# A change to a kernel

A Trainium2 kernel in raw Bass. Each change is traced through the code before it is run; then its result is given, and at the end why.

## The inputs

From the reference program:

~~~python
D_MODEL = 2048
BATCH = 1
SEQ = 256
DEPTH = 2
CHUNK = 64
EPS = 1e-6
M_HEADS = 8
M_DV = D_MODEL // 2 // M_HEADS
M_DK = M_DV // 2
M_CONV = 4
G_HEADS = 4
G_DV = D_MODEL // 2 // G_HEADS
G_DK = G_DV // 2
G_RANK = 16
G_TAU = 16.0
S5_GROUP = 16
S5_GROUPS = D_MODEL // S5_GROUP
S5_STATE = 64
D_FF = ((8 * D_MODEL) // 3 + 127) // 128 * 128
FFN_CONV = 3
M_QK = M_HEADS * M_DK
M_V = M_HEADS * M_DV
G_QK = G_HEADS * G_DK
G_V = G_HEADS * G_DV
SPLITS = (M_QK, M_QK, M_V, M_V, M_HEADS, M_HEADS, G_QK, G_QK, G_V, G_V, G_RANK)
SPLIT_IDX = tuple(np.cumsum(SPLITS)[:-1].tolist())
IN_WIDTH = sum(SPLITS)
MIX_WIDTH = M_V + G_V
N_EVEN = (DEPTH + 1) // 2
N_ODD = DEPTH // 2
kernel_name = "hybrid_mlstm_gla_s5_streaming_encoder"
~~~

The reference program's inputs, by name, type and shape:

~~~text
x: float32 [1, 256, 2048]
norm_mix: float32 [2, 2048]
norm_ffn: float32 [2, 2048]
ffn_w_up: float32 [2, 2048, 11008]
ffn_conv_w: float32 [2, 3, 11008]
ffn_conv_b: float32 [2, 11008]
ffn_w_down: float32 [2, 5504, 2048]
norm_final: float32 [2048]
w_in: float32 [1, 2048, 6176]
m_conv_w: float32 [1, 4, 1024]
m_conv_b: float32 [1, 1024]
m_b_igate: float32 [1, 8]
m_b_fgate: float32 [1, 8]
m_head_norm: float32 [1, 1024]
g_w_gate: float32 [1, 16, 512]
g_b_gate: float32 [1, 512]
g_head_norm: float32 [1, 1024]
w_out: float32 [1, 2048, 2048]
s5_lambda_re: float32 [1, 128, 64]
s5_lambda_im: float32 [1, 128, 64]
s5_log_dt: float32 [1, 128]
s5_b_re: float32 [1, 128, 64, 16]
s5_b_im: float32 [1, 128, 64, 16]
s5_c_re: float32 [1, 128, 16, 64]
s5_c_im: float32 [1, 128, 16, 64]
s5_d: float32 [1, 2048]
s5_w_glu: float32 [1, 2048, 2048]
s5_b_glu: float32 [1, 2048]
~~~

## The kernel

This version passes the check below. Parts that the changes do not touch are left out, as marked.

~~~python
import math
from contextlib import ExitStack, contextmanager
import concourse.bass as bass
from concourse import mybir
P = 128
D = 2048
L = 256
KT = D // P
FF = ((8 * D) // 3 + P - 1) // P * P
FT = FF // P
EPS = 1e-6
M_HEADS, M_DV, M_DK = 8, 128, 64
G_HEADS, G_DV, G_DK, G_RANK, G_TAU = 4, 256, 128, 16, 16.0
HEADS = M_HEADS + G_HEADS
# ... lines 15 to 17 left out
T5 = 4
C5 = L // T5
SLOTS = 4
# ... lines 21 to 38 left out
Q_GLU = Q_DN0 + KT
Q_UP1 = Q_GLU + KT
# ... lines 41 to 44 left out
COLS = {}
# ... lines 46 to 56 left out
        self.eng, self.sem, self.n, self.off = eng, sem, 0, 0
# ... lines 58 to 69 left out
def hybrid_encoder(nc, t, out):
    f32, f32r, i32, u32 = mybir.dt.float32, mybir.dt.float32r, mybir.dt.int32, mybir.dt.uint32
    ACT, ALU = mybir.ActivationFunctionType, mybir.AluOpType
    V, A, G, TE = nc.vector, nc.scalar, nc.gpsimd, nc.tensor
    MUL, ADD, SUB, MAX, MIN = ALU.mult, ALU.add, ALU.subtract, ALU.max, ALU.min
    ctx = ExitStack()
    with ctx:
        def sem(name):
            return ctx.enter_context(nc.semaphore(name))
# ... lines 79 to 83 left out
        s5_rot = nc.dram_tensor("s5_rot", [KT, P, 2, 4 * C5], f32, kind="Internal").ap()
        u_dram = nc.dram_tensor("u_dram", [KT // 2, P, T5 * 2 * C5], f32, kind="Internal").ap()
        y_dram = nc.dram_tensor("y_dram", [4, 4, P, 4 * C5], f32, kind="Internal").ap()
# ... lines 87 to 90 left out
        with ExitStack() as phase:
            def ph(name, shape, dt=f32):
                return phase.enter_context(nc.sbuf_tensor(name, shape, dt))
            bc_in = ph("bc_in", [P, 2, 2, 4, 2, S5_P])
            pt = ph("pt", [P, 2, 4, 2, T5 * S5_P])
            cp = ph("cp", [P, 2, 2, 4, T5 * S5_P])
            bbar = ph("bbar", [P, 2, 4, 2, S5_P])
            k_win = ph("k_win", [P, T5, S5_P, T5])
            pow_in = ph("pow_in", [P, PAIRS, T5, 2])
            us = ph("us", [P, T5, KT, C5])
# ... lines 101 to 110 left out
        ut = sb("ut", [P, 2, 4, L])
        th = sb("th", [P, 2, L])
        lowt = sb("lowt", [P, 2, L])
        sumt = sb("sumt", [P, 2, L])
        tab = sb("tab", [P, 3, 2 * L])
        cgv = sb("cgv", [P, 2, L])
        cg, cv = cgv[:, 0, :], cgv[:, 1, :]
# ... lines 118 to 125 left out
        with ExitStack() as phase:
            gqk = ph("gqk", [P, 2 * G_HEADS, L])
            mqk = ph("mqk", [P, 8, L])
            vals = ph("vals", [P, 2, KT * P])
            gates = ph("gates", [P, KT, L])
            nt = ph("nt", [P, KT, L])
            decay = ph("decay", [P, G_HEADS, L])
            xk = ph("xk", [P, 2, G_HEADS, L])
            at = ph("at", [P, G_HEADS, 3, P])
            masks = ph("masks", [P, 7, P])
            a_t = ph("a_t", [P, 2, M_HEADS])
        with ExitStack() as phase:
            aa = ph("aa", [P, FT, 2, L], f32r)
            ah, al = aa[:, :, 0, :], aa[:, :, 1, :]
        with ExitStack() as phase:
            pad = ph("pad", [P, ROT_FREE, 2, L])
            rot_c = ph("rot_c", [P, PAIRS, C5])
            rot_s = ph("rot_s", [P, PAIRS, C5])
            rot_t = ph("rot_t", [P, 2, PAIRS * C5 // 2])
        with ExitStack() as phase:
            uu = ph("uu", [P, 4, 4, 4, C5])
            yg = ph("yg", [P, 4, 4, 4, C5])
            p_op = ph("p_op", [P, SLOTS, 4 * 2, S5_N])
# ... lines 149 to 155 stand in the diff
        def col(name, j=0, n=P):
            return par[0:n, COLS[name] + j:COLS[name] + j + 1]
        ones_l = ones[:, 0:1].broadcast_to([P, L])
        sq = cgv[:, :, :].rearrange("p a b -> p (a b)")
        flat = ut[:, :, :, :].rearrange("p a b t -> p (a b t)")
# ... lines 161 to 163 left out
        pt_t = ut[:, 0, 0:2, :].rearrange("p a b -> p (a b)")
        bd = th[:, :, :].rearrange("p a b -> p (a b)").rearrange("p (s m d c) -> p s m d c", s=2, m=4, d=2)
        bb = lowt[:, 0, :].rearrange("p (x m c) -> p x m c", x=4, m=4)
        pq_pt = sumt[:, :, :].rearrange("p a (m c r) -> p a m c r", m=4, r=T5)
        pq_cp = cgv[:, :, :].rearrange("p a (m c r) -> p a m c r", m=4, r=T5)
        dd, rss, rr = rstd[0:HEADS, :], sqt_root[0:HEADS, :], ssq[0:HEADS, :]
        glr = cv[0:G_RANK, :]
        wg = nt[0:G_RANK, 0:2, :].rearrange("p a b -> p (a b)")
# ... lines 172 to 184 stand in the diff
        z5 = nt[:, 2:8, :].rearrange("p a b -> p (a b)").rearrange("p (n m) -> p n m", m=PAIRS)
        z = lambda n: z5[:, n, :]
        lam = nt[:, 8, 0:3 * PAIRS].rearrange("p (a m) -> p a m", a=3)
        zv_all = nt[:, 9:16, :].rearrange("p a b -> p (a b)").rearrange("p (n v m) -> p n v m", v=2, m=PAIRS)
        zv = lambda n: zv_all[:, n - 6, :, :]
# ... lines 190 to 220 left out
        rows_done, dd_new, root_rows = sem("rows_done"), sem("dd_new"), sem("root_rows")
        rr_new, rr_bc = sem("rr_new"), sem("rr_bc")
        mix_new, mixh_new, mixl_new = sem("mix_new"), sem("mixh_new"), sem("mixl_new")
        us_new, u_out, uk_new = sem("us_new"), sem("u_out"), sem("uk_new")
        u_in = [sem(f"u_in{x}") for x in range(KT // 2)]
# ... lines 226 to 235 stand in the diff
            for j in js:
                s, first, per = place(b0, n, j)
                a.wait_ge(raw_full[s], 16 * first + 16 * per * i)
                if b0 + j >= RING or not isinstance(i, int):
                    a.wait_ge(block_used, b0 + j - RING + 1 + n * i)
                A.activation(hi[:, s, :], raw[:, s, :], ACT.Copy).then_inc(hi_done, 1)
        def dve_split(v, b0, n, i, js):
            for j in js:
                s, _, _ = place(b0, n, j)
                v.wait_ge(hi_done, b0 + j + 1 + n * i)
                V.tensor_tensor(lo[:, s, :], raw[:, s, :], hi[:, s, :].bitcast(f32),
                                SUB).then_inc(lo_done, 1)
        def pe_tile(p, b0, n, i, j0, q, q_i, blocks, x2, ready):
            bank = acc[q % 2]
# ... lines 250 to 252 left out
            for m, nk in enumerate(blocks):
# ... lines 254 to 256 left out
                for x in range(nk):
                    w = slice(x * P, x * P + P)
                    if k == 0:
                        TE.matmul(bank[:, :], hi[:, s, w], x2[:, k, :, :], start=True, stop=False)
                        last = TE.matmul(bank[:, L:], lo[:, s, w], x2[:, k, 0, :], start=False, stop=False)
                    else:
                        TE.matmul(bank[:, L:], lo[:, s, w], x2[:, k, 0, :], start=False, stop=False)
                        last = TE.matmul(bank[:, :], hi[:, s, w], x2[:, k, :, :], start=False,
                                         stop=k == total - 1)
                    k += 1
                last.then_inc(block_used, 1)
        def low_half(a, q, used, **kw):
            a.wait_ge(block_used, used)
            A.activation(lowt[:, q % 2, :], acc[q % 2][:, L:], ACT.Copy, **kw).then_inc(low_done, 1)
        def joined(v, q, low):
            v.wait_ge(low_done, low)
            return V.tensor_tensor(sumt[:, q % 2, :], acc[q % 2][:, 0:L], lowt[:, q % 2, :], ADD)
        def pool_squares(g, chain, n, q0, new=tile_read):
# ... lines 275 to 284 left out
        def pe_norm(p, n):
            p.wait_ge(ssq_ready, n - 1)
            TE.matmul(pb[5][:, 0:L], ones[:, :], ssq[:, :], start=True, stop=True).then_inc(norm_sum, 1)
        def act_norm(a, n):
            a.wait_ge(norm_sum, n)
            A.activation(sqt_root[:, :], pb[5][:, 0:L], ACT.Sqrt, bias=col("eps"),
                         scale=1.0 / D).then_inc(norm_root, 1)
# ... lines 292 to 294 left out
        def dve_scaled(v, n, gain):
            for q in range(4):
                if q >= 2:
                    v.wait_ge(xl_new, 4 * (n - 1) + q - 1)
                for k in range(4 * q, 4 * q + 4):
                    last = V.scalar_tensor_tensor(ut[:, q % 2, k % 4, :], h[:, k, :], col(gain, k),
                                                  rstd[:, :], MUL, MUL)
                last.then_inc(u_new, 1)
# ... lines 303 to 305 left out
        def dve_low(v, n, q):
            v.wait_ge(xh_new, 4 * (n - 1) + q + 1)
            V.tensor_tensor(xl[:, 4 * q:4 * q + 4, :], ut[:, q % 2, :, :],
                            xh[:, 4 * q:4 * q + 4, :].bitcast(f32), SUB).then_inc(xl_new, 1)
        def act_high(a, n):
            for q in range(4):
                a.wait_ge(u_new, 4 * (n - 1) + q + 1)
                A.activation(xh[:, 4 * q:4 * q + 4, :], ut[:, q % 2, :, :], ACT.Copy).then_inc(xh_new, 1)
        block = ctx.enter_context(nc.Block())
        @block.sync
        def _(sp):
# ... lines 317 to 333 left out
            def fetch_down(name, b0, before=None, start=0):
                w = t[name]
                def pair(i):
                    for m in range(2):
# ... lines 338 to 340 left out
                        for j, nk in enumerate(DOWN_BLOCKS):
# ... lines 342 to 347 left out
            def load_bc(i, s):
# ... lines 349 to 354 left out
                for part, name in enumerate(("s5_b", "s5_c")):
                    sp.dma_start(bc_in[:, s, part, :, :, :].rearrange("p m a n -> p (m a n)"),
# ... lines 357 to 377 left out
            def load_rot(kt):
                s = kt % SLOTS
                if kt >= SLOTS:
                    sp.wait_ge(xo_new, kt - SLOTS + 1)
                sp.dma_start(rot[:, s, :, :, :].rearrange("p a m c -> p a (m c)"),
                             s5_rot[kt, :, :, :]).then_inc(rot_full[s], 16)
            def load_t(kt):
                s = kt % SLOTS
                sp.wait_ge(s5_dma_t, 16 * (kt + 1))
                if kt >= SLOTS:
                    sp.wait_ge(y_done, kt - SLOTS + 1)
                sp.dma_start(t_op[:, s, :, :], s5_t[kt, :, :].rearrange("(m x) (j n) -> (x j) m n", m=4, j=T5)
                             ).then_inc(t_full[s], 16)
            def load_c(kt):
                s = kt % SLOTS
                sp.wait_ge(s5_dma_c[kt % 2], 16 * (kt // 2 + 1))
                if kt >= SLOTS:
                    sp.wait_ge(y_done, kt - SLOTS + 1)
                sp.dma_start(c_op[:, s, :, :].rearrange("p x n -> p (x n)"), s5_c[kt, :, :]).then_inc(c_full[s], 16)
            def store_y(q):
                sp.wait_ge(yg_pair, 2 * q + 2)
                sp.dma_start(y_dram[q, :, :, :].rearrange("m x n -> x m n"),
                             yg[:, q, :, :, :].rearrange("p m k c -> p m (k c)")).then_inc(ys_out[q], 16)
# ... lines 401 to 448 left out
        def _(g):
# ... lines 450 to 468 left out
            for part in TWO_PI:
                chain(G.tensor_scalar(z(12), z(1), -part, None, MUL))
# ... lines 471 to 476 left out
            def cmul(o, x, y, tmp):
# ... lines 478 to 481 left out
                G.tensor_tensor(o[0], o[0], tmp[0], SUB)
# ... lines 483 to 536 left out
            chain(G.tensor_tensor(skip[:, :, :], rtmp[:, 0, 0:S5_P].unsqueeze(1).broadcast_to([P, KT, S5_P]),
                                  par[:, COLS["s5_d"]:COLS["s5_d"] + KT].unsqueeze(2).broadcast_to([P, KT, S5_P]),
# ... lines 539 to 541 left out
            for m in range(8):
# ... lines 543 to 547 left out
                mid = b[:, :, 0, n - 1:n].broadcast_to([P, G_HEADS * L // (2 * n), n])
                G.tensor_tensor(v[:, :, 0, :], mid, b[:, :, 0, :], SUB)
                G.tensor_tensor(v[:, :, 1, :], b[:, :, 1, :], mid, SUB).then_inc(gla_x, 1)
# ... lines 551 to 556 left out
            def turns(n, m0, m1):
                pr = slice(m0, m1)
                w = rot_t[:, :, :].rearrange("p a b -> p (a b)")[:, 0:4 * (m1 - m0) * n].rearrange(
                    "p (x m c) -> p x m c", x=4, c=n)
                gr, gi = (rho[:, 0, part, pr].unsqueeze(2).broadcast_to([P, m1 - m0, n]) for part in range(2))
# ... lines 562 to 566 left out
                G.tensor_tensor(rot_c[:, pr, n:2 * n], w[:, 0], w[:, 1], SUB)
                return G.tensor_tensor(rot_s[:, pr, n:2 * n], w[:, 2], w[:, 3], ADD)
            def next_unit():
# ... lines 570 to 573 left out
                G.tensor_tensor(gr, rtmp[:, 0, :], rtmp[:, 1, :], SUB)
# ... lines 575 to 578 left out
            for part, x in enumerate((rot_c, rot_s)):
                G.tensor_scalar(x[:, :, 1], rho[:, 1, part, :], 1.0, None, MUL)
                ins = G.tensor_scalar(rho[:, 0, part, :], rho[:, 1, part, :], 1.0, None, MUL)
# ... lines 582 to 614 left out
            def input_powers(kt):
# ... lines 616 to 620 left out
                pairs = slice(4 * kt, 4 * kt + 4)
                br, bi = bc_in[:, s, 0, :, 0, :], bc_in[:, s, 0, :, 1, :]
                fr, fi = (coef[:, part, pairs].unsqueeze(2).broadcast_to([P, 4, S5_P]) for part in range(2))
                for x, (b, f) in enumerate(((br, fr), (bi, fi), (br, fi), (bi, fr))):
                    ins = G.tensor_tensor(bb[:, x], b, f, MUL)
                chain(ins)
                G.tensor_tensor(bbar[:, s, :, 0, :], bb[:, 0], bb[:, 1], SUB)
                G.tensor_tensor(bbar[:, s, :, 1, :], bb[:, 2], bb[:, 3], ADD).then_inc(s5_b_new, 1)
                g.wait_ge(s5_b_new, kt + 1)
                for part in range(2):
                    for d in range(2):
                        ins = G.tensor_tensor(
                            pq_pt[:, d], bbar[:, s, :, d, :].unsqueeze(3).broadcast_to([P, 4, S5_P, T5]),
                            pow_in[:, pairs, :, (part + d) % 2].unsqueeze(2).broadcast_to([P, 4, S5_P, T5]), MUL)
                    chain(ins)
                    o = pt[:, s, :, part, :].rearrange("p m (c r) -> p m c r", c=S5_P)
                    ins = G.tensor_tensor(o, pq_pt[:, 0], pq_pt[:, 1], ADD if part else SUB)
                    if part == 0:
# ... lines 639 to 650 left out
                else:
                    chain(ins)
            for kt in range(KT):
                input_powers(kt)
                if kt >= 1:
# ... lines 656 to 672 stand in the diff
        def _(a):
            chain = Chain(a, act_chain)
            for q in range(4):
                a.wait_ge(x_in[q], 16)
                if q >= 2:
                    a.wait_ge(sq_used, q - 1)
                A.activation(ut[:, q % 2, :, :], h[:, 4 * q:4 * q + 4, :], ACT.Square).then_inc(sq_new, 1)
# ... lines 680 to 685 left out
            A.activation(xk[:, 0, :, :], xk[:, 0, :, :], ACT.Exp)
            chain(A.activation(rows[:, 2, :], rows[:, 2, :], ACT.Exp))
            A.activation(xk[:, 0, :, :], xk[:, 0, :, :], ACT.Ln, bias=col("one"))
            A.activation(rows[:, 2, :], rows[:, 2, :], ACT.Ln, bias=col("one", n=M_HEADS)).then_inc(ln_done, 1)
            with a.Fori(0, 4) as i:
                for m in range(2):
                    act_split(a, B_IN + 4, 4, i, range(2 * m, 2 * m + 2))
                    low_half(a, 1 + m, B_IN + 4 + 2 * m + 4 * i,
                             scale=par[:, bass.ds(COLS["gqk_scale"] + 2 * i + m, 1)])
            def tanh_of_conv(i, m):
                a.wait_ge(conv_new, 1 + m + 2 * i)
                A.activation(th[:, m, :], cg[:, :], ACT.Tanh, scale=0.5).then_inc(tanh_done, 1)
# ... lines 698 to 711 left out
            A.activation(exp_m, rows[:, 4, :], ACT.Exp, scale=-1.0).then_inc(em_new, 1)
            for i in range(8):
                act_split(a, B_IN + 36, 4, i, range(2))
                a.wait_ge(gla_x, i + 1)
                A.activation(xk[:, i % 2, :, :], xk[:, i % 2, :, :], ACT.Exp,
                             scale=1.0 / G_TAU).then_inc(gla_e, 1)
                act_split(a, B_IN + 36, 4, i, range(2, 4))
                if i % 2 == 1:
                    g = i // 2
                    a.wait_ge(block_used, B_IN + 34 + V_BLOCKS * (g + 1))
                    A.activation(vals[:, 1, 4 * P * g:4 * P * (g + 1)], (pb[5] if g % 2 == 0 else acc[1])[:, :],
                                 ACT.Copy).then_inc(v_copied, 1)
            def numerators(m):
# ... lines 725 to 727 left out
                if m < M_HEADS:
                    A.activation(nt[:, m, :], pb[4][:, 0:L], ACT.Copy)
                    A.activation(sq[:, 0:L], pb[4][:, 0:L], ACT.Square).then_inc(num_read, 1)
                else:
                    x = 2 * m - M_HEADS
                    A.activation(nt[:, x:x + 2, :], pb[4][:, :].rearrange("p (a b) -> p a b", a=2), ACT.Copy)
                    A.activation(sq, pb[4][:, :], ACT.Square).then_inc(num_read, 1)
            for k in range(16):
# ... lines 736 to 740 left out
                if 0 <= m < M_HEADS:
                    a.wait_ge(xe_new, m + 1)
                    A.activation(xe[:, m % 2, :, :], xe[:, m % 2, :, :], ACT.Exp).then_inc(e_new, 1)
# ... lines 744 to 747 left out
                A.activation(th[:, k % 2, :], sumt[:, (17 + k) % 2, :], ACT.Tanh,
                             scale=0.5).then_inc(tanh_done, 1)
            numerators(HEADS - 1)
            a.wait_ge(dd_new, 1)
            A.activation(rss, rss, ACT.Sqrt, bias=col("eps", n=HEADS),
                         scale=col("inv_dv", n=HEADS)).then_inc(root_rows, 1)
            for k in range(KT):
                a.wait_ge(mix_new, k + 1)
                A.activation(xh[:, k, :], ut[:, 0, k % 4, :], ACT.Copy).then_inc(mixh_new, 1)
            with a.Fori(0, KT // 2) as i:
                act_split(a, B_OUT + LEAD, 4, i, range(4))
            def ffn(b_up, b_dn, q_up, n, layer):
                act_norm(a, n)
                act_high(a, 2 + layer)
                def high(i):
                    a.wait_ge(a_new, layer * FT + i + 1)
                    A.activation(ah[:, bass.ds(i, 1), :], th[:, 1:2, :], ACT.Copy).then_inc(ah_new, 1)
                def up_pair(i, first):
# ... lines 766 to 771 left out
                    A.activation(th[:, 0, :], cg[:, :], ACT.Tanh, scale=0.5).then_inc(tanh_done, 1)
                    low_half(a, q_up + 1, b_up + 4 + 4 * i)
                up_pair(0, True)
                if layer == 0:
# ... lines 776 to 778 left out
                    for part, x in enumerate((rot_c, rot_s)):
                        a.dma_start(s5_rot[:, :, part, :].rearrange("k p n -> p k n"),
# ... lines 781 to 790 left out
                if layer == 0:
# ... lines 792 to 799 left out
                    A.activation(sqt_root[:, 0:C5], pb[5][:, 0:C5], ACT.Sqrt, bias=col("eps"),
                                 scale=1.0 / D).then_inc(norm_root, 1)
# ... lines 802 to 812 left out
            def gained(i, s):
                kt = 2 * i + s
                a.wait_ge(tile_read, Q_DN0 + 1 + kt)
                A.activation(us[:, :, bass.ds(kt, 1), :].squeeze(2),
                             h[:, bass.ds(kt, 1), :].squeeze(1).rearrange("p (c j) -> p j c", j=T5), ACT.Copy,
                             scale=par[:, bass.ds(COLS["g_mix1"] + kt, 1)]).then_inc(us_new, 1)
# ... lines 819 to 824 left out
            def diagonal(i, s):
# ... lines 826 to 829 left out
                for two in range(2):
                    r = slice(S5_N * two, S5_N * (two + 1))
                    ins = A.activation(bd[r, s, :, :, S5_P * two:S5_P * (two + 1)], bbar[r, s, :, :, :], ACT.Copy)
                ins.then_inc(s5_bd_new, 1)
            def store_p_t(i, s):
# ... lines 835 to 839 left out
                A.activation(pt_t, pb[0][:, :], ACT.Copy)
                k = pb[2][:, 0:S5_P * T5].rearrange("p (c r) -> p c r", r=T5)
                for j in range(T5):
                    ins = A.activation(k_win[:, j, :, j:T5], k[:, :, 0:T5 - j], ACT.Copy)
# ... lines 844 to 860 left out
                if not (first and m == 0):
                    store_p_t(*last_kt)
            ffn(B_UP0, B_DN0, Q_UP0, 2, 0)
            def steps_of(kt):
                if kt >= 2:
# ... lines 866 to 900 stand in the diff
            gelu_high(3)
            with a.Fori(0, KT // 4) as i:
                for m in range(4):
# ... lines 904 to 910 stand in the diff
        @block.vector
        def _(v):
            chain = Chain(v, dve_chain)
            LN2 = (0.693359375, -2.12194440e-4)
            v.wait_ge(s5_in, 16)
            chain(V.tensor_scalar(z(0), lam[:, 2, :], -87.3, 88.0, MAX, MIN))
            chain(V.tensor_scalar(z(1), z(0), 1.0 / math.log(2.0), MAGIC, MUL, ADD))
            chain(V.tensor_scalar(z(1), z(1), MAGIC, None, SUB))
            for part in LN2:
                chain(V.scalar_tensor_tensor(z(0), z(1), -part, z(0), MUL, ADD))
# ... lines 921 to 937 left out
            V.tensor_scalar(rows[:, 0, :], acc[0][0:8, 0:L], col("b_i", n=8), None, ADD)
            V.tensor_scalar(rows[:, 1, :], acc[0][32:40, 0:L], col("b_f", n=8), None, ADD)
            V.tensor_scalar(glr, acc[0][64:80, 0:L], 1.0, None, MUL).then_inc(tile_read, 1)
# ... lines 941 to 947 left out
            with v.Fori(0, 4) as i:
                for m in range(2):
                    dve_split(v, B_IN + 4, 4, i, range(2 * m, 2 * m + 2))
                    v.wait_ge(low_done, 1 + m + 2 * i)
                    V.scalar_tensor_tensor(gqk[:, 2 * i + m, :], acc[(1 + m) % 2][:, 0:L],
                                           par[:, bass.ds(COLS["gqk_scale"] + 2 * i + m, 1)],
                                           lowt[:, (1 + m) % 2, :], MUL, ADD).then_inc(tile_read, 1)
            V.memset(neg_m, 0.0)
            v.wait_ge(ln_done, 1)
            V.scalar_tensor_tensor(rows[:, 3, :], rows[:, 1, :], 0.0, rows[:, 2, :], MIN, SUB)
            chain(V.scalar_tensor_tensor(xk[:, 0, :, :], xk[:, 1, :, :], 0.0, xk[:, 0, :, :], MIN, SUB))
# ... lines 959 to 962 left out
            chain(V.tensor_tensor(rows[:, 3, :], rows[:, 0, :], rows[:, 2, :], SUB))
# ... lines 964 to 966 left out
            def conv(q, low, used, o, base, taps):
                joined(v, q, low).then_inc(tile_read, 1)
                v.wait_ge(tile_read, used)
                x = sumt[:, q % 2, :]
# ... lines 971 to 979 left out
            def silu(i, m):
                v.wait_ge(tanh_done, 1 + m + 2 * i)
                chain(V.scalar_tensor_tensor(mqk[:, bass.ds(2 * i + m, 1), :], th[:, m:m + 1, :], 1.0,
                                             cgv[:, 0:1, :], ADD, MUL))
            def conv_tile(i, m):
# ... lines 985 to 989 left out
                conv(9 + m, 9 + m + 2 * i, 10 + m + 2 * i, cg, COLS["mconv"] + 5 * (2 * i + m), 4)
# ... lines 991 to 996 left out
            def value_half(g):
                v.wait_ge(block_used, B_IN + 34 + V_BLOCKS * (g + 1))
                banks = pb[4:6] if g % 2 == 0 else acc
# ... lines 1000 to 1010 left out
            def gla_copy(m):
# ... lines 1012 to 1021 left out
                for x in range(2):
                    ins = V.copy_predicated(at[:, 2 * x:2 * x + 2, 0::2, :],
                                            mask.unsqueeze(1).unsqueeze(1).broadcast_to([P, 2, 2, P]),
# ... lines 1025 to 1054 left out
            for k in range(16):
# ... lines 1056 to 1064 left out
                if k < M_HEADS:
                    V.tensor_scalar(gates[:, k, :], th[:, k % 2, :], 1.0, None, ADD).then_inc(gate_new, 1)
                else:
                    V.scalar_tensor_tensor(gates[:, k, :], th[:, k % 2, :], 1.0, sumt[:, (17 + k) % 2, :],
# ... lines 1069 to 1081 left out
            def mix_low(k):
                v.wait_ge(mixh_new, k + 1)
                V.tensor_tensor(xl[:, k, :], ut[:, 0, k % 4, :], xh[:, k, :].bitcast(f32), SUB).then_inc(mixl_new, 1)
            for k in range(KT):
                v.wait_ge(rr_bc, k + 1)
                gain = col("g_mhead", k) if k < M_HEADS else col("g_ghead", k - M_HEADS)
                chain(V.scalar_tensor_tensor(ut[:, 1, k % 4, :], nt[:, k, :], gain, pb[k % 2][:, 0:L], MUL, MUL))
                V.scalar_tensor_tensor(ut[:, 0, k % 4, :], ut[:, 1, k % 4, :], 0.5, gates[:, k, :],
# ... lines 1090 to 1093 left out
            def residual_tile(i, m, q0, used):
                v.wait_ge(block_used, used)
                chain(V.tensor_tensor(h[:, 2 * i + m, :], acc[(q0 + m) % 2][:, 0:L], h[:, 2 * i + m, :], ADD))
                V.tensor_tensor(h[:, 2 * i + m, :], acc[(q0 + m) % 2][:, L:], h[:, 2 * i + m, :],
# ... lines 1098 to 1102 left out
            def ffn(b_up, b_dn, q_up, q_dn, n, layer, gain):
# ... lines 1104 to 1106 left out
                def product(i):
                    v.wait_ge(tanh_done, 24 + layer * (FT + KT) + 1 + i)
                    chain(V.scalar_tensor_tensor(cg[:, :], th[:, 0, :], 1.0, cg[:, :], ADD, MUL))
                    V.scalar_tensor_tensor(th[:, 1, :], cg[:, :], 0.5, cv[:, :], MUL, MUL).then_inc(a_new, 1)
                def low(i):
                    v.wait_ge(ah_new, layer * FT + 1 + i)
                    V.tensor_tensor(al[:, bass.ds(i, 1), :], th[:, 1:2, :],
                                    ah[:, bass.ds(i, 1), :].bitcast(f32), SUB).then_inc(al_new, 1)
                def up_pair(i, first):
# ... lines 1116 to 1119 left out
                    conv(q_up, n_up + 1 + 2 * i, q_up + 1 + 2 * i, cg, COLS[f"up{layer}"] + 8 * i, 3)
# ... lines 1121 to 1143 left out
            def output_products(i, s, part):
                kt = 2 * i + s
                cr, ci = bc_in[:, s, 1, :, 0, :], bc_in[:, s, 1, :, 1, :]
                for d, (x, y) in enumerate(((cr, 2 * part), (ci, 1 - part))):
                    last = V.tensor_tensor(
                        pq_cp[:, d], x.unsqueeze(3).broadcast_to([P, 4, S5_P, T5]),
                        powers[:, bass.ds(4 * kt, 4), 0:T5, y].unsqueeze(2).broadcast_to([P, 4, S5_P, T5]), MUL)
                last.then_inc(s5_cq_new, 1)
            def output_sum(i, s, part):
                o = cp[:, s, part, :, :].rearrange("p m (c r) -> p m c r", c=S5_P)
                return V.tensor_tensor(o, pq_cp[:, 0], pq_cp[:, 1], SUB)
# ... lines 1155 to 1169 left out
                dve_split(v, B_DN0 + LEAD, 12, i, range(6 * s + 3, 6 * s + 4))
                v.wait_ge(s5_cq_new, 3 * kt + 3)
                output_sum(i, s, 1).then_inc(s5_kt_new, 1)
                dve_split(v, B_DN0 + LEAD, 12, i, range(6 * s + 4, 6 * s + 6))
                residual_tile(i, s, Q_DN0, B_DN0 + 6 * s + 6 + 12 * i)
            ffn(B_UP0, B_DN0, Q_UP0, Q_DN0, 2, 0, "g_ffn0")
            v.wait_ge(block_used, B_GLU)
            V.tensor_scalar(hb_glu[:, :], par[:, COLS["b_glu"]:COLS["b_glu"] + KT], 0.5, None, MUL)
            V.memset(lowt[:, :, :].rearrange("p s (m c) -> p (s m) c", c=C5)[:, :, 0], 0.0).then_inc(x_zero, 1)
            v.wait_ge(norm_root, 3)
            chain(V.reciprocal(rr5, sqt_root[:, 0:C5]))
            def scaled(q, k0, k1):
                for x in range(2 * q + k0 // 2, 2 * q + k1 // 2):
                    v.wait_ge(u_in[x], 16)
                x = uu[:, q, :, k0:k1, :]
                V.tensor_tensor(x, x, rr5.unsqueeze(1).unsqueeze(1).broadcast_to([P, 4, k1 - k0, C5]),
                                MUL).then_inc(uk_new, 1)
            def rotate_in(kt):
                s, o = kt % SLOTS, kt % 2
                v.wait_ge(x_done, kt + 1)
# ... lines 1190 to 1204 stand in the diff
                v.wait_ge(r_new, kt + 1)
# ... lines 1206 to 1231 stand in the diff
                    rotate_in(kt + 1)
                if kt < KT:
# ... lines 1234 to 1243 stand in the diff
            gelu_low(3)
            with chain.loop(0, KT // 4, 4) as i:
                for m in range(4):
                    dve_split(v, B_GLU + LEAD, 8, i, range(2 * m, 2 * m + 2))
                    joined(v, Q_GLU + m, N_GLU + 1 + m + 4 * i).then_inc(tile_read, 1)
                    v.wait_ge(tanh_done, 24 + FT + 1 + m + 4 * i)
                    chain(V.scalar_tensor_tensor(cg[:, :].rearrange("p (j c) -> p j c", j=T5),
# ... lines 1251 to 1257 stand in the diff
            for q in range(4):
                for k in range(4 * q, 4 * q + 4):
                    ins = V.scalar_tensor_tensor(fin[:, k, :], h[:, k, :], col("g_final", k), rstd[:, :], MUL, MUL)
                ins.then_inc(fin_new, 1)
        @block.tensor
        def _(p):
            p.wait_ge(consts_ready, 1)
            for q in range(4):
                p.wait_ge(sq_new, q + 1)
                for k in range(4):
                    last = TE.matmul(pb[5][:, 0:L], ones[:, :], ut[:, q % 2, k, :], start=q == 0 and k == 0,
                                     stop=q == 3 and k == 3)
                last.then_inc(sq_used if q < 3 else norm_sum, 1)
# ... lines 1271 to 1274 left out
            for j in range(2):
                p.wait_ge(lo_done, j + 1)
                u_ready(1)(BT * j + BT)
                for x in range(BT):
                    k, w = BT * j + x, slice(x * P, x * P + P)
                    TE.matmul(acc[0][:, 0:L], hi[:, j, w], xx[:, k, 0, :], start=k == 0, stop=False)
                    TE.matmul(acc[0][:, 0:L], hi[:, j, w], xx[:, k, 1, :], start=False, stop=False)
                    last = TE.matmul(acc[0][:, 0:L], lo[:, j, w], xx[:, k, 0, :], start=False, stop=k == KT - 1)
                last.then_inc(block_used, 1)
            p.wait_ge(gate_in, 16)
            p.wait_ge(tile_read, 1)
            for x in range(G_HEADS):
                last = TE.matmul(pb[x // 2][:, (x % 2) * L:(x % 2) * L + L], wg[:, x * P:(x + 1) * P], glr,
                                 start=True, stop=True)
            last.then_inc(z_done, 1)
# ... lines 1290 to 1294 left out
            def value_blocks(g, js):
                banks = pb[4:6] if g % 2 == 0 else acc
# ... lines 1297 to 1302 left out
                for j in js:
# ... lines 1304 to 1306 left out
                    for x in range(2):
                        k, w = 2 * j + x, slice(x * 4 * P, (x + 1) * 4 * P)
                        for half in range(2):
                            r = slice(half * P, (half + 1) * P)
                            TE.matmul(banks[half][:, :], xh[:, k, r], hi[:, s, w], start=k == 0, stop=False)
                            TE.matmul(banks[half][:, :], xh[:, k, r], lo[:, s, w], start=False, stop=False)
                            last = TE.matmul(banks[half][:, :], xl[:, k, r], hi[:, s, w], start=False,
                                             stop=k == KT - 1)
                    last.then_inc(block_used, 1)
            p.wait_ge(rows_new, 1)
            for half in range(2):
                last = TE.transpose(pb[3][:, half * M_HEADS:(half + 1) * M_HEADS],
                                    rows[:, 3, half * P:(half + 1) * P], ident[0:M_HEADS, 0:M_HEADS])
            last.then_inc(a_turned, 1)
            def gla_level(m):
# ... lines 1322 to 1328 left out
                for x in range(G_HEADS):
                    if m == 0:
                        last = TE.matmul(pb[0][:, x * P:(x + 1) * P], xk[:, 0, x, 0:P], xk[:, 0, x, P:L],
                                         start=True, stop=True)
                        continue
                    for c in range(2):
                        w = slice(c * P, (c + 1) * P)
                        lhs, rhs = (xk[:, s, x, w], xk[:, s, x, w]) if m < 8 else (gqk[:, 4 + x, w], gqk[:, x, w])
                        last = TE.matmul(pb[2 * s + x // 2][:, (x % 2 * 2 + c) * P:(x % 2 * 2 + c + 1) * P],
                                         lhs, rhs, start=True, stop=True)
                last.then_inc(gla_mm, 1)
# ... lines 1340 to 1344 left out
            def scores(m):
                s = m % 2
                r = slice(M_DK * (m % 2), M_DK * (m % 2) + M_DK)
# ... lines 1348 to 1351 left out
                TE.matmul(pb[s][:, 0:L], ident[0:HEADS, m:m + 1].broadcast_to([HEADS, P]), neg_m,
                          start=True, stop=True).then_inc(nm_bc, 1)
                TE.matmul(pb[2 + s][:, 0:L], mqk[r, 4 + m // 2, 0:P], mqk[r, m // 2, :], start=True, stop=True)
                TE.matmul(pb[2 + s][:, L:L + P], mqk[r, 4 + m // 2, P:L], mqk[r, m // 2, P:L],
# ... lines 1356 to 1358 left out
            def squares(m):
                p.wait_ge(num_read, m + 1)
                for e in range(1 if m < M_HEADS else 2):
                    last = TE.matmul(pb[5][0:HEADS, L:], select(m), sq[:, e * L:(e + 1) * L], start=False,
                                     stop=m == HEADS - 1 and e == 1, skip_group_check=True)
                last.then_inc(rows_done, 1)
            def mlstm_head(m):
# ... lines 1366 to 1371 left out
                vs = slice(m * P, (m + 1) * P)
                s0, s1 = st[:, s, 0:2, :].rearrange("p a t -> p (a t)"), st[:, s, 2, :]
                TE.matmul(pb[5][0:HEADS, 0:L], select(m), s0, start=m == 0, stop=m == M_HEADS - 1,
                          skip_group_check=True)
                TE.matmul(pb[5][0:HEADS, P:L], select(m), s1, start=False, stop=m == M_HEADS - 1,
                          skip_group_check=True)
                TE.matmul(pb[4][:, 0:L], vals[:, 0, vs], s0, start=True, stop=True)
                TE.matmul(pb[4][:, P:L], vals[:, 1, vs], s1, start=False, stop=True,
                          skip_group_check=True).then_inc(num_done, 1)
            def gla_head(m):
                squares(M_HEADS + m - 1)
                for e in range(2):
                    vs = slice((M_HEADS + 2 * m + e) * P, (M_HEADS + 2 * m + e + 1) * P)
                    TE.matmul(pb[4][:, e * L:(e + 1) * L], vals[:, 0, vs],
                              at[:, m, 0:2, :].rearrange("p a t -> p (a t)"), start=True, stop=True)
                    last = TE.matmul(pb[4][:, e * L + P:(e + 1) * L], vals[:, 1, vs], at[:, m, 2, :],
                                     start=False, stop=True, skip_group_check=True)
                last.then_inc(num_done, 1)
# ... lines 1390 to 1403 left out
            for k in range(KT):
# ... lines 1405 to 1407 left out
                TE.matmul(pb[k % 2][:, 0:L], ident[0:HEADS, m:m + 1].broadcast_to([HEADS, P]), rr,
# ... lines 1409 to 1428 left out
            halves = [slice(S5_N * two, S5_N * (two + 1)) for two in range(2)]
            def kt_turn(i, s, wait):
# ... lines 1431 to 1436 left out
                for m in range(4):
                    for part in range(2):
                        TE.matmul(pb[2][32 * m:32 * m + 32, 0:T5 * S5_P], bd[:, s, m, part, :],
                                  cp[:, s, part, m, :], start=part == 0, stop=False, skip_group_check=True)
                TE.matmul(pb[2][:, 0:S5_P * T5].rearrange("p (c r) -> p c r", r=T5)[:, :, 0], ident[:, :],
                          skip[:, bass.ds(kt, 1), :].squeeze(1), start=False, stop=True, skip_group_check=True)
                for part in range(2):
                    for m in range(4):
                        for r in halves:
                            x = (4 * part + m) * S5_N
                            last = TE.matmul(pb[0][r, x:x + S5_N], pt[r, s, m, part, :], ident[r, r],
                                             start=True, stop=True)
                last.then_inc(s5_kt_turned, 1)
            ffn(B_UP0, B_DN0, Q_UP0, Q_DN0, 2, 0)
            p.wait_ge(ssq_ready, 2)
            for j in range(T5):
                last = TE.matmul(pb[5][:, 0:C5], steps[:, j, :, :, :].rearrange("p w q r -> p (w q r)"),
                                 ssq[:, :].rearrange("p (c j) -> p j c", j=T5)[:, j], start=j == 0, stop=j == T5 - 1)
            last.then_inc(norm_sum, 1)
            def chunk_states(kt):
# ... lines 1457 to 1468 stand in the diff
            def chunk_outputs(kt):
                s, o, bank = kt % SLOTS, kt % 2, pb[kt // 2 % 2]
                p.wait_ge(t_full[s], 16 * (kt // SLOTS) + 16)
                if o == 0 and kt >= 4:
                    p.wait_ge(yg_pair, kt // 2 - 1)
                cols = [slice(m * 2 * C5 + o * C5, m * 2 * C5 + (o + 1) * C5) for m in range(4)]
                for m in range(4):
                    for r in halves:
                        TE.matmul(bank[r, cols[m]], t_op[r, s, m, :], uu[r, kt // 4, m, kt % 4, :],
                                  start=o == 0 and m == 0, stop=False, skip_group_check=True)
                p.wait_ge(c_full[s], 16 * (kt // SLOTS) + 16)
# ... lines 1480 to 1497 stand in the diff
def _blocks(w, columns):
    import numpy as np
    k, n = w.shape
    w = w.reshape(k // (BT * P), BT, P, columns, P).transpose(3, 0, 2, 1, 4)
# ... lines 1502 to 1505 left out
def lay_out(inp):
# ... lines 1507 to 1550 left out
    def states(x):
        return np.ascontiguousarray(x.reshape(PAIRS, 2 * S5_N, *x.shape[2:]).swapaxes(0, 1))
    dt = np.repeat(f["s5_log_dt"][0][:, None], S5_N, 1)
    arrays["lam"] = np.stack([states(f["s5_lambda_re"][0]), states(f["s5_lambda_im"][0]), states(dt)], 1)
    arrays["s5_b"] = np.stack([states(f["s5_b_re"][0]), states(f["s5_b_im"][0])], 2).reshape(P, -1)
    cre, cim = (f[f"s5_c_{k}"][0].transpose(0, 2, 1) for k in ("re", "im"))
    arrays["s5_c"] = np.stack([states(cre), states(cim)], 2).reshape(P, -1)
# ... lines 1558 to 1573 left out
~~~

## The check

Each version is built for the chip and then run in the instruction-level simulator with its race detector on. The run must end, and the outputs must be finite and agree with the reference within bounds. A version can fail by a data race, a semaphore race, a deadlock, NaN or inf, wrong values, a read of memory that it has not written, or a refusal by the build. The simulator fills memory that was never written with NaN and refuses most reads of bytes that still belong to an earlier tile.

## Change 1, to the kernel above

~~~diff
--- before.py
+++ after.py
@@ -149,7 +149,7 @@
             c_op = ph("c_op", [P, SLOTS, 2 * 4, T5 * S5_P])
             t_op = ph("t_op", [P, SLOTS, 4, T5 * S5_P])
             rot = ph("rot", [P, SLOTS, 2, 4, C5])
-            qq = ph("qq", [P, 2, 3, 4, C5])
+            qq = ph("qq", [P, 2, 2, 4, C5])
         psum = [ctx.enter_context(nc.psum_tensor(f"bank{i}", [P, 512], f32)) for i in range(8)]
         acc = psum[0:2]
         pb = psum[2:8]
@@ -172,13 +172,14 @@
         neg_m, exp_m = sqt[0:HEADS, :], ssq[0:M_HEADS, :]
         fin = uu[:, :, :, :, :].rearrange("p q m k c -> p (q m k c)").rearrange("p (k t) -> p k t", k=KT)
         ych = uu
-        xo = ut[:, :, :, :].rearrange("p s (a b) (m c) -> p s a b m c", a=2, m=4)
-        ta = cgv[:, :, :].rearrange("p a (m c) -> p a m c", m=4)
-        tb = th[:, :, :].rearrange("p a (m c) -> p a m c", m=4)
-        tas, tbs = (ta, tab[:, 0, :].rearrange("p (a m c) -> p a m c", a=2, m=4)), \
-            (tb, tab[:, 1, :].rearrange("p (a m c) -> p a m c", a=2, m=4))
-        gl = (sumt[:, :, :].rearrange("p a b -> p (a b)"), tab[:, 2, :])
-        rdat = lowt[:, :, :].rearrange("p s (m c) -> p s m c", m=4)
+        turned_back = [x.rearrange("p a b -> p (a b)").rearrange("p (a z m c) -> p a z m c", a=2, z=2, m=4)
+                       for x in (ut[:, 0, :, :], tab[:, 1:3, :])]
+        xo = ut[:, 1, :, :].rearrange("p a b -> p (a b)").rearrange("p (s z m c) -> p s z m c", s=2, z=2, m=4)
+        by_cos = (cgv[:, :, :].rearrange("p a (m c) -> p a m c", m=4),
+                  tab[:, 0, :].rearrange("p (a m c) -> p a m c", a=2, m=4))
+        by_sin = [acc[o][:, :].rearrange("p (a m c) -> p a m c", a=2, m=4) for o in range(2)]
+        rdat = pb[5][:, :].rearrange("p (s m c) -> p s m c", s=2, m=4)
+        states = pb[2:5]
         rr5 = rstd[:, 0:C5]
         def tiles(x, q):
             return x[:, 4 * q:4 * q + 4, :].rearrange("p k (j c) -> p j k c", j=T5)
@@ -226,10 +227,10 @@
         p_full, c_full, t_full, rot_full = ([sem(f"{x}_full{s}") for s in range(SLOTS)] for x in ("p", "c", "t", "rot"))
         x_zero = sem("x_zero")
         x_done, x_read, in_new = sem("x_done"), sem("x_read"), sem("in_new")
-        r_new, q_new, neg_new, xo_new = sem("r_new"), sem("q_new"), sem("neg_new"), sem("xo_new")
-        y_done, gl_sq, yg_pair = sem("y_done"), sem("gl_sq"), sem("yg_pair")
+        r_new, q_new, xo_new = sem("r_new"), sem("q_new"), sem("xo_new")
+        y_done, yg_pair = sem("y_done"), sem("yg_pair")
         ys_out, ys_in = ([sem(f"{x}{q}") for q in range(4)] for x in ("ys_out", "ys_in"))
-        gl_t, gl_th, glh_new, gll_new = (sem(n) for n in ("gl_t", "gl_th", "glh_new", "gll_new"))
+        glh_new, gll_new = sem("glh_new"), sem("gll_new")
         def place(b0, n, j):
             return (b0 + j) % RING, (b0 + j) // RING + 1, n // RING
         def act_split(a, b0, n, i, js):
@@ -656,17 +657,21 @@
                     tile_squares(kt - 1)
             tile_squares(KT - 1)
             g.wait_ge(s5_dma_p, 16 * KT)
-            chain(G.memset(ut[:, :, :, :].rearrange("p s a (m c) -> p (s a m) c", c=C5)[:, :, 0], 0.0))
+            chain(G.memset(xo.rearrange("p s z m c -> p (s z m) c")[:, :, 0], 0.0))
             for kt in range(KT):
                 s, o = kt % SLOTS, kt % 2
+                w = turned_back[o]
                 g.wait_ge(q_new, kt + 1)
-                g.wait_ge(neg_new, kt + 1)
+                if kt >= 2:
+                    g.wait_ge(xo_new, kt - 1)
+                for a in range(2):
+                    ins = G.tensor_tensor(w[:, a, :, :, 1:], qq[:, o, :, :, 0:C5 - 1],
+                                          rot[:, s, a, :, 0:C5 - 1].unsqueeze(1).broadcast_to([P, 2, 4, C5 - 1]), MUL)
+                chain(ins)
                 if kt >= 2:
                     g.wait_ge(y_done, kt - 1)
-                for a, q in enumerate((slice(1, 3), slice(0, 2))):
-                    ins = G.tensor_tensor(xo[:, o, a, :, :, 1:], qq[:, o, q, :, 0:C5 - 1],
-                                          rot[:, s, a, :, 0:C5 - 1].unsqueeze(1).broadcast_to([P, 2, 4, C5 - 1]), MUL)
-                ins.then_inc(xo_new, 1)
+                G.tensor_tensor(xo[:, o, 0, :, 1:], w[:, 0, 0, :, 1:], w[:, 1, 1, :, 1:], SUB)
+                G.tensor_tensor(xo[:, o, 1, :, 1:], w[:, 0, 1, :, 1:], w[:, 1, 0, :, 1:], ADD).then_inc(xo_new, 1)
             pool_squares(g, chain, 4, 0, glu_new)
             pool_squares(g, chain, 5, Q_DN1)
         @block.scalar
@@ -866,35 +871,22 @@
                     a.wait_ge(q_new, kt - 1)
                 A.activation(rdat[:, kt % 2, :, 1:], r_step[:, 4 * kt:4 * kt + 4].unsqueeze(2).broadcast_to(
                     [P, 4, C5 - 1]), ACT.Copy).then_inc(r_new, 1)
-            def negative(kt):
-                a.wait_ge(q_new, kt + 1)
-                if kt >= 2:
-                    a.wait_ge(xo_new, kt - 1)
-                A.activation(qq[:, kt % 2, 0, :, :], qq[:, kt % 2, 2, :, :], ACT.Copy, scale=-1.0).then_inc(neg_new, 1)
-            def gelu_square(x):
+            def gelu(x):
                 a.wait_ge(y_done, 2 * x + 2)
-                if x >= 2:
-                    a.wait_ge(yg_pair, x - 1)
-                A.activation(gl[x % 2], pb[x % 2][:, :], ACT.Square).then_inc(gl_sq, 1)
-            def gelu_tanh(x):
-                a.wait_ge(gl_t, x + 1)
-                A.activation(gl[x % 2], gl[x % 2], ACT.Tanh,
-                             scale=0.044715 * math.sqrt(2 / math.pi)).then_inc(gl_th, 1)
+                A.activation(yg[:, x // 2, :, x % 2 * 2:x % 2 * 2 + 2, :],
+                             pb[x % 2][:, :].rearrange("p (m k c) -> p m k c", m=4, k=2),
+                             ACT.Gelu_apprx_tanh).then_inc(yg_pair, 1)
             def gelu_high(q):
                 a.wait_ge(ys_in[q], 16)
                 A.activation(tiles(xh, q), ych[:, q, :, :, :], ACT.Copy).then_inc(glh_new, 1)
             a.wait_ge(x_zero, 1)
             steps_of(0)
             steps_of(1)
-            for kt in range(KT + 3):
-                if kt < KT:
-                    negative(kt)
+            for kt in range(KT + 2):
                 if kt + 2 < KT:
                     steps_of(kt + 2)
                 if kt >= 3 and kt % 2 == 1:
-                    gelu_square((kt - 3) // 2)
-                if kt >= 4 and kt % 2 == 0:
-                    gelu_tanh((kt - 4) // 2)
+                    gelu((kt - 3) // 2)
                 if kt in (10, 14):
                     gelu_high((kt - 10) // 4)
             gelu_high(2)
@@ -904,7 +896,7 @@
                     act_split(a, B_GLU + LEAD, 8, i, range(2 * m, 2 * m + 2))
                     low_half(a, Q_GLU + m, B_GLU + 2 * m + 2 + 8 * i)
                     a.wait_ge(tile_read, Q_GLU + 1 + m + 4 * i)
-                    A.activation(th[:, m % 2, :], sumt[:, (Q_GLU + m) % 2, :], ACT.Tanh, scale=0.25,
+                    A.activation(th[:, m % 2, :], sumt[:, (Q_GLU + m) % 2, :], ACT.Tanh, scale=0.5,
                                  bias=hb_glu[:, bass.ds(4 * i + m, 1)]).then_inc(tanh_done, 1)
             ffn(B_UP1, B_DN1, Q_UP1, 4, 1)
             act_norm(a, 5)
@@ -1175,8 +1167,8 @@
             ffn(B_UP0, B_DN0, Q_UP0, Q_DN0, 2, 0, "g_ffn0")
             v.wait_ge(block_used, B_GLU)
             V.tensor_scalar(hb_glu[:, :], par[:, COLS["b_glu"]:COLS["b_glu"] + KT], 0.5, None, MUL)
-            V.memset(lowt[:, :, :].rearrange("p s (m c) -> p (s m) c", c=C5)[:, :, 0], 0.0).then_inc(x_zero, 1)
             v.wait_ge(norm_root, 3)
+            V.memset(rdat.rearrange("p s m c -> p (s m) c")[:, :, 0], 0.0).then_inc(x_zero, 1)
             chain(V.reciprocal(rr5, sqt_root[:, 0:C5]))
             def scaled(q, k0, k1):
                 for x in range(2 * q + k0 // 2, 2 * q + k1 // 2):
@@ -1190,15 +1182,15 @@
                 v.wait_ge(rot_full[s], 16 * (kt // SLOTS) + 16)
                 if kt >= 2:
                     v.wait_ge(q_new, kt - 1)
-                x = pb[3 + o][:, :].rearrange("p (a m c) -> p a m c", a=2, m=4)
-                for a, to in enumerate((tas[o], tbs[o])):
+                x = states[(kt + 1) % 3][:, :].rearrange("p (a m c) -> p a m c", a=2, m=4)
+                for a, to in enumerate((by_cos[o], by_sin[o])):
                     ins = V.tensor_tensor(to, x, rot[:, s, a, :, :].unsqueeze(1).broadcast_to([P, 2, 4, C5]), MUL)
                 ins.then_inc(x_read, 1)
             def turned(kt):
                 o = kt % 2
                 v.wait_ge(x_read, kt + 1)
-                V.tensor_tensor(tas[o][:, 0], tas[o][:, 0], tbs[o][:, 1], ADD)
-                V.tensor_tensor(tas[o][:, 1], tas[o][:, 1], tbs[o][:, 0], SUB).then_inc(in_new, 1)
+                V.tensor_tensor(by_cos[o][:, 0], by_cos[o][:, 0], by_sin[o][:, 1], ADD)
+                V.tensor_tensor(by_cos[o][:, 1], by_cos[o][:, 1], by_sin[o][:, 0], SUB).then_inc(in_new, 1)
             def scan(kt):
                 o = kt % 2
                 v.wait_ge(in_new, kt + 1)
@@ -1206,26 +1198,17 @@
                 if kt >= 2:
                     v.wait_ge(xo_new, kt - 1)
                 for part in range(2):
-                    ins = V.tensor_tensor_scan(qq[:, o, 1 + part, :, :].rearrange("p m c -> p (m c)"),
+                    ins = V.tensor_tensor_scan(qq[:, o, part, :, :].rearrange("p m c -> p (m c)"),
                                                rdat[:, o, :, :].rearrange("p m c -> p (m c)"),
-                                               tas[o][:, part].rearrange("p m c -> p (m c)"), 0.0, MUL, ADD)
+                                               by_cos[o][:, part].rearrange("p m c -> p (m c)"), 0.0, MUL, ADD)
                 ins.then_inc(q_new, 1)
-            def gelu_cube(x):
-                v.wait_ge(gl_sq, x + 1)
-                V.scalar_tensor_tensor(gl[x % 2], gl[x % 2], 1.0 / 0.044715, pb[x % 2][:, :], ADD, MUL).then_inc(gl_t, 1)
-            def gelu_out(x):
-                v.wait_ge(gl_th, x + 1)
-                V.scalar_tensor_tensor(yg[:, x // 2, :, x % 2 * 2:x % 2 * 2 + 2, :],
-                                       gl[x % 2].rearrange("p (m k c) -> p m k c", m=4, k=2), 1.0,
-                                       pb[x % 2][:, :].rearrange("p (m k c) -> p m k c", m=4, k=2),
-                                       ADD, MUL).then_inc(yg_pair, 1)
             def gelu_low(q):
                 v.wait_ge(glh_new, q + 1)
                 V.tensor_tensor(tiles(xl, q), ych[:, q, :, :, :], tiles(xh, q).bitcast(f32), SUB).then_inc(gll_new, 1)
             scaled(0, 0, 2)
             scaled(0, 2, 4)
             rotate_in(0)
-            for kt in range(KT + 4):
+            for kt in range(KT):
                 if kt < KT:
                     turned(kt)
                 if kt + 1 < KT:
@@ -1234,10 +1217,6 @@
                     scan(kt)
                 if kt in (0, 3, 6):
                     scaled(kt // 3 + 1, 0, 4)
-                if kt >= 4 and kt % 2 == 0:
-                    gelu_cube((kt - 4) // 2)
-                if kt >= 5 and kt % 2 == 1:
-                    gelu_out((kt - 5) // 2)
                 if kt in (11, 15):
                     gelu_low((kt - 11) // 4)
             gelu_low(2)
@@ -1251,7 +1230,7 @@
                                                  th[:, m % 2, :].rearrange("p (j c) -> p j c", j=T5), 1.0,
                                                  ych[:, bass.ds(i, 1), :, m, :].squeeze(1), ADD, MUL))
                     hv = h[:, bass.ds(4 * i + m, 1), :].squeeze(1).rearrange("p (c j) -> p j c", j=T5)
-                    V.scalar_tensor_tensor(hv, cg[:, :].rearrange("p (j c) -> p j c", j=T5), 0.25, hv,
+                    V.scalar_tensor_tensor(hv, cg[:, :].rearrange("p (j c) -> p j c", j=T5), 0.5, hv,
                                            MUL, ADD).then_inc(glu_new, 1)
             ffn(B_UP1, B_DN1, Q_UP1, Q_DN1, 4, 1, "g_ffn1")
             dve_norm(v, chain, 5)
@@ -1457,12 +1436,12 @@
                 s = kt % SLOTS
                 p.wait_ge(p_full[s], 16 * (kt // SLOTS) + 16)
                 p.wait_ge(uk_new, kt // 2 + 1 if kt < 4 else kt // 4 + 2)
-                if kt >= 2:
-                    p.wait_ge(x_read, kt - 1)
+                if kt >= 3:
+                    p.wait_ge(x_read, kt - 2)
                 for part in range(2):
                     for m in range(4):
                         for r in halves:
-                            last = TE.matmul(pb[3 + kt % 2][r, part * L + m * C5:part * L + (m + 1) * C5],
+                            last = TE.matmul(states[(kt + 1) % 3][r, part * L + m * C5:part * L + (m + 1) * C5],
                                              p_op[r, s, 4 * part + m, :], uu[r, kt // 4, m, kt % 4, :],
                                              start=True, stop=True)
                 last.then_inc(x_done, 1)
@@ -1480,18 +1459,19 @@
                 p.wait_ge(xo_new, kt + 1)
                 for m in range(4):
                     for part in range(2):
-                        for a in range(2):
-                            for r in halves:
-                                last = TE.matmul(bank[r, cols[m]], c_op[r, s, 4 * part + m, :], xo[r, o, a, part, m, :],
-                                                 start=False, stop=part == 1 and a == 1, skip_group_check=True)
+                        for r in halves:
+                            last = TE.matmul(bank[r, cols[m]], c_op[r, s, 4 * part + m, :], xo[r, o, part, m, :],
+                                             start=False, stop=part == 1, skip_group_check=True)
                 last.then_inc(y_done, 1)
             chunk_states(0)
             chunk_states(1)
             p.wait_ge(s5_p_out, KT)
-            for kt in range(2, KT + 2):
+            chunk_states(2)
+            for kt in range(3, KT + 3):
                 if kt < KT:
                     chunk_states(kt)
-                chunk_outputs(kt - 2)
+                chunk_outputs(kt - 3)
+            p.wait_ge(in_new, KT)
             pairs_of_tiles(B_GLU, Q_GLU, KT // 2, xx, lambda k: p.wait_ge(gll_new, -(-k // 4)))
             ffn(B_UP1, B_DN1, Q_UP1, Q_DN1, 4, 1)
             pe_norm(p, 5)
~~~

### Trace

1. The diff hunk by hunk.
 - `qq` shrinks to `[P, 2, 2, 4, C5]`.
 - `xo` becomes half of `ut`. `turned_back` takes `ut[:, 0]` and `tab[:, 1:3]`. `by_cos` is `cgv` or `tab[:, 0]`, `by_sin` is `acc[0..1]`, `rdat` is `pb[5]`, and `states` is `pb[2:5]`. `gl`, `tb` and the `lowt` rows are dropped.
 - Semaphores `neg_new`, `gl_sq`, `gl_t` and `gl_th` go.
 - GpSimd makes four products into `w`, then a SUB and an ADD into `xo`.
 - ScalarE loses `negative` and the two-step gelu, and gains one `Gelu_apprx_tanh`. The tanh scale goes from 0.25 to 0.5.
 - VectorE moves the memset to `rdat` in PSUM, rotates via `by_cos`/`by_sin`, and loses `gelu_cube`/`gelu_out`. The final factor goes from 0.25 to 0.5.
 - TensorE rotates three state banks, contracts a smaller `xo`, and waits `in_new` KT before the GLU.

2. Shapes, with C5 = 64. `ut[:, 0]` has 4·256 = 1024 = 2·2·4·64, `tab[:, 1:3]` has 1024, and `xo` has 1024. `by_cos` has 512 in both forms, `acc[o]` 512, and `rdat` 2·4·64 = 512 fp32, which is exactly one bank. All fit, and `qq` shrinks.

3. Arithmetic of `xo`. The old form gave (re, im)·cos plus (-im, re)·sin, summed in the matmul. The new form is `w[:, 0, 0] - w[:, 1, 1]` = re·cos - im·sin, and `w[:, 0, 1] + w[:, 1, 0]` = im·cos + re·sin. They are equal. Column 0 of `w` is never written, but every read starts at `1:`; column 0 of `xo` is memset. No NaN enters here.

4. Scaling. Old `yg` was (1 + tanh)·y = 2·gelu. New `yg` is gelu, so the sigmoid argument scale doubles to 0.5 and the outer factor doubles to 0.5. `hb_glu` is already 0.5·b. This is consistent.

5. Operand legality. Rotation reads one PSUM tensor (`states`) and SBUF `rot`. `turned` reads SBUF `by_cos` and PSUM `by_sin`. The scan reads PSUM `rdat` and SBUF `by_cos`. Each has one PSUM tensor input, which meets the Trainium skill's PSUM page. All PSUM writes are fp32. GpSimd touches only `qq`, `rot`, `ut` and `tab`, none in PSUM.

6. State banks. kt = 0, 1, 2, 3 use `pb[3]`, `pb[4]`, `pb[2]`, `pb[3]`. chunk_states(3) waits `x_read` 1, so rotate_in(0) has finished with `pb[3]`. kt = 15 uses `states[1]` and waits `x_read` 13, i.e. rotate_in(12), which is also `states[1]`. `pb[2]` was last read by ScalarE in `store_p_t`, and TensorE waits `s5_p_out` KT before chunk_states(2). Closed.

7. Could the deeper pipeline deadlock? chunk_outputs(kt-3) follows chunk_states(kt).
 - At VectorE kt = 3, rotate_in(4) waits `x_done` 5, so TensorE must pass chunk_outputs(0), needing `xo_new` 1. scan(0) is already done.
 - `uk_new` 3 comes from scaled(1) at kt = 0.
 - scan(3) waits `xo_new` 2, and GpSimd kt = 1 needs only q_new 2.
 - In the middle, chunk_outputs(8) waits `yg_pair` 3, from gelu(2) at ScalarE kt = 7. That follows steps_of(9), waiting q_new 8 from scan(7). scan(7) needs `xo_new` 6, which needs `y_done` 4. No cycle.
 - At the end, ScalarE kt = 17 runs gelu(7), waiting `y_done` 16; TensorE's kt = 18 gives outputs(15). VectorE kt = 15 still reaches gelu_low(1).

8. Reuse by GpSimd. `w` for kt is reused from kt-2, guarded by `xo_new` kt-1, which counts the ADD that read it. `xo[:, o]` waits `y_done` kt-1. `load_rot` waits `xo_new` kt-3, and its ADD follows the chained products that read `rot`. scan(kt) waits `xo_new` kt-1 before rewriting `qq[:, o]`. Closed.

9. `acc` is now VectorE scratch. The GLU matmuls write it after `p.wait_ge(in_new, KT)`, the increment on the last read of `by_sin`. Before, `block_used` B_GLU and VectorE's own residual reads precede rotate_in(0). Closed.

10. `pb[5]` at the start. The memset follows `v.wait_ge(norm_root, 3)`, so ScalarE's Sqrt has read the sum. ScalarE waits `x_zero` before writing columns `1:`, and scan waits for `r_new`. Bytes are written before they are read.

11. `pb[5]` in the loop: which engines use the bank together? ScalarE writes `rdat[:, kt % 2, :, 1:]`, and VectorE's `tensor_tensor_scan` reads `rdat[:, o, :, :]`. Both halves are now in one 2 KiB bank on all partitions; formerly they were in `lowt`, SBUF.
 - steps_of(kt) waits only `q_new` kt-1, i.e. scan(kt-2), the previous user of its own half.
 - scan(kt-1) waits `in_new` kt, the wait for `r_new` (a left-out line in this hunk, shown as `v.wait_ge(r_new, kt + 1)` in the listing), and `xo_new`.
 - For steps_of(5): it may start at `q_new` 4, after scan(3). scan(4) needs `r_new` 5, from steps_of(4). Nothing orders steps_of(5) against scan(4).

12. Even at the start, steps_of(0) and steps_of(1) run back to back, and scan(0) may start at `r_new` 1 while steps_of(1) writes. The bytes are disjoint, but the Trainium skill's PSUM page measures a ScalarE write against a VectorE read in one bank × quadrant as PSUM_COLLISION, disjoint columns included. It asks for guarding by bank.

13. Does timing hide it? VectorE does turned and rotate_in between scans, about four instructions, while ScalarE's write covers 252 elements. Usually the write would finish first. ScalarE can be late: at odd kt, `gelu` waits `y_done`, and then the next steps_of can fall beside a scan. No semaphore excludes it.

14. Other shared banks. `gelu(x)` reads `pb[x % 2]` after `y_done` 2x+2, and TensorE returns to that bank only after `yg_pair` x+1. `by_sin` is VectorE's alone. These close.

15. Weighing. Values, waits and progress hold. The one open place is `rdat` in `pb[5]`: ScalarE's write of one half and VectorE's scan of the other share a bank with no order. The timing margin leaves a fair chance that it is not reported. The forecast is an unordered PSUM bank conflict.

Verdict before the run: it fails with a data race (chance of passing: 45 in 100).

### Result

The version failed with a data race.

~~~text
PsumBankConflict: PSUM bank conflict (core 0): DVE READ(bank7) and the earlier Activation WRITE(bank7) both use PSUM bank 7, partitions 0-31, and nothing orders them: the earlier instruction is Activation instruction #897 and engine DVE is only synchronized with Activation instructions through #896.
Prior Instruction I-3159 : ACT Activation out=[dt.float32@bank7_set+257:[[512, 128], [64, 4], [1, 63]]] in=[dt.float32@r_step_set+4:[[64, 128], [1, 4], [0, 63]], 0, 1, 0] func=ActivationFunctionType.Copy  update:S[r_new]++1
Current Instruction I-4826 : DVE TensorScalarPtr wait:S[r_new]>=1 out=[dt.float32@qq_set:[[1024, 128], [1, 256]]] in=[dt.float32@bank7_set:[[512, 128], [1, 256]], 0, dt.float32@cgv_set:[[512, 128], [1, 256]]] op0=AluOpType.mult reverse0=False op1=AluOpType.add reverse1=False apply_transpose=False is_tensor_scalar_addr=False is_scalar_tensor_tensor=True is_tensor_tensor_scan=True negate_second_output=False 
~~~

## Trying a fix

Steps 11 and 12 found this: bank 7 is `pb[5]`. The Activation write at offset 257 is `steps_of(1)`, while the DVE scan at offset 0 is `scan(0)`, waiting `r_new` >= 1. SBUF `lowt` removes the bank conflict without serialising the two halves; every PSUM bank is already assigned.

~~~diff
--- before.py
+++ after.py
@@ -179,5 +179,5 @@
                   tab[:, 0, :].rearrange("p (a m c) -> p a m c", a=2, m=4))
         by_sin = [acc[o][:, :].rearrange("p (a m c) -> p a m c", a=2, m=4) for o in range(2)]
-        rdat = pb[5][:, :].rearrange("p (s m c) -> p s m c", s=2, m=4)
+        rdat = lowt[:, :, :].rearrange("p s (m c) -> p s m c", m=4)
         states = pb[2:5]
         rr5 = rstd[:, 0:C5]
~~~

The two `rdat` halves return to disjoint SBUF bytes, with no bank rule between them. The memset still follows `block_used` B_GLU, and half reuse still waits `q_new`. The GLU's first `low_half` follows TensorE's last output, hence `xo_new` 16 and `q_new` 16. No space is added. Remaining risk lies in faults hidden by the early stop: the new gelu, `tab` reuse or the three-bank pipeline. Their traced waits make passing likely. Chance of passing: 84 in 100.

The patched version passed the check.

The pass confirms that no reported fault lay behind the bank conflict; the patched version was not run on a chip. The patch cures the fault: no PSUM bank holds `rdat` any more. It gives up that placement alone and keeps the overlap of `steps_of` with the scan. A wait in `steps_of(kt)` for `q_new` kt from kt = 1 on could instead keep `pb[5]`, losing that overlap; it was not run.

## Why change 1 failed

The deciding rule is from the Trainium skill's PSUM page: two engines on one bank and quadrant must be ordered, even at disjoint columns. The reuse wait `a.wait_ge(q_new, kt - 1)` guards only a half against its own earlier reader.

Before the change `rdat` lay in `lowt`, in SBUF, where unordered accesses to disjoint halves do not collide.

A chip is at risk too: the page measures a ScalarE write against a VectorE read as PSUM_COLLISION. Whether these two overlap in time there was not run.

The trace in hindsight. Step 12 decided it, with the pair `steps_of(1)` and `scan(0)`. Step 11 gives the same gap later in the loop, at `steps_of(5)` against `scan(4)`.

Step 15 is false in "The timing margin leaves a fair chance that it is not reported". The message judges by synchronization, "only synchronized with Activation instructions through #896", so the margin in instructions could not hide it. Step 13's "Usually the write would finish first" was a guess about timing.

The counts in steps 6 to 8 hold on recount. The `xo` and gelu arithmetic of steps 3 and 4 is kept in the patched version, so its pass settles those doubts for the check.

To carry over. When a double-buffered tile moves from SBUF into one PSUM bank, check that, in every quadrant that both engines use, every access by one engine to either half is ordered with the other engine's access to the other half: a wait that guards only the reuse of each half is not enough.
